# A change to a kernel

A Trainium2 kernel in Tile. Each change is traced through the code before it is run; then its result is given, and at the end why.

## The inputs

From the reference program:

~~~python
D_MODEL = 1024
BATCH = 1
SEQ = 256
DEPTH = 1
GRID_W = 64
D_MIX = D_MODEL
HEAD_DIM = 64
N_Q_HEADS = 8
N_KV_HEADS = 2
GQA_GROUP = N_Q_HEADS // N_KV_HEADS
ATTN_W = N_Q_HEADS * HEAD_DIM
KV_W = N_KV_HEADS * HEAD_DIM
LRU_W = D_MIX - ATTN_W
LRU_BLOCKS = 8
LRU_BW = LRU_W // LRU_BLOCKS
LRU_C = 8.0
CONV_W = 4
CONV_PAD_L = 2
ROPE_THETA = 10000.0
ROPE_HALF = HEAD_DIM // 2
Q_BLOCK = 128
N_EXPERTS = 32
TOP_K = 4
D_FF = D_MODEL
SWIGLU_ALPHA = 1.702
SWIGLU_LIMIT = 7.0
MOE_BLOCK = 256
NORM_EPS = 1e-5
IN_W = ATTN_W + 2 * KV_W + 2 * LRU_W
kernel_name = 'hybrid_attn_rglru_moe_encoder'
_drawn_inputs = setup_inputs
def setup_inputs(seed: int = 0) -> dict:
    key = jax.random.key(seed)
    ks = jax.random.split(key, 32)
    f32 = jnp.float32
    L = DEPTH
    def nrm(k, shape, fan_in):
        return jax.random.normal(k, shape, f32) * (fan_in ** -0.5)
    def gain(k, shape):
        return 1.0 + 0.05 * jax.random.normal(k, shape, f32)
    def bias(k, shape, s=0.01):
        return s * jax.random.normal(k, shape, f32)
    u = jax.random.uniform(ks[10], (L, 2, LRU_W), f32, minval=0.9, maxval=0.999)
    sgm = u ** (1.0 / LRU_C)
    lru_lam = jnp.log(sgm) - jnp.log1p(-sgm)
    return {
        'x': jax.random.normal(ks[0], (BATCH, SEQ, D_MODEL), f32),
        'norm1_g': gain(ks[1], (L, D_MODEL)),
        'w_in': nrm(ks[2], (L, D_MODEL, IN_W), D_MODEL),
        'q_norm_g': gain(ks[3], (L, HEAD_DIM)),
        'k_norm_g': gain(ks[4], (L, HEAD_DIM)),
        'conv_w': nrm(ks[5], (L, CONV_W, LRU_W), CONV_W),
        'conv_b': bias(ks[6], (L, LRU_W)),
        'lru_wa': nrm(ks[7], (L, 2, LRU_BLOCKS, LRU_BW, LRU_BW), LRU_BW),
        'lru_ba': bias(ks[8], (L, 2, LRU_W), 0.1),
        'lru_wi': nrm(ks[9], (L, 2, LRU_BLOCKS, LRU_BW, LRU_BW), LRU_BW),
        'lru_bi': bias(ks[11], (L, 2, LRU_W), 0.1),
        'lru_lam': lru_lam,
        'attn_out_g': gain(ks[12], (L, ATTN_W)),
        'lru_out_g': gain(ks[13], (L, LRU_W)),
        'w_out': nrm(ks[14], (L, D_MIX, D_MODEL), D_MIX),
        'norm2_g': gain(ks[15], (L, D_MODEL)),
        'w_router': nrm(ks[16], (L, D_MODEL, N_EXPERTS), D_MODEL),
        'b_router': bias(ks[17], (L, N_EXPERTS)),
        'w_gate': nrm(ks[18], (L, N_EXPERTS, D_MODEL, D_FF), D_MODEL),
        'b_gate': bias(ks[19], (L, N_EXPERTS, D_FF)),
        'w_up': nrm(ks[20], (L, N_EXPERTS, D_MODEL, D_FF), D_MODEL),
        'b_up': bias(ks[21], (L, N_EXPERTS, D_FF)),
        'w_down': nrm(ks[22], (L, N_EXPERTS, D_FF, D_MODEL), D_FF),
        'b_down': bias(ks[23], (L, N_EXPERTS, D_MODEL)),
        'final_g': gain(ks[24], (D_MODEL,)),
    }
def setup_inputs(seed=0):
    import zlib
    import numpy as np
    out = dict(_drawn_inputs(seed))
    spreads = {}
    factors = {'b_gate': 8.0, 'b_up': 23.963, 'b_down': 8.0}
    for name, (base, spread) in spreads.items():
        noise = np.random.default_rng([zlib.crc32(name.encode()), seed]).standard_normal(out[name].shape)
        drawn = base * np.exp(spread * noise) if base else spread * noise
        out[name] = __import__('jax').numpy.asarray(drawn.astype(out[name].dtype))
    for name, factor in factors.items():
        out[name] = (out[name] * factor).astype(out[name].dtype)
    return out
~~~

## The kernel

This version passes the check below.

~~~python
import math
from contextlib import ExitStack
import numpy as np
import concourse.bass as bass
import concourse.tile as tile
from concourse import mybir
from concourse.masks import make_identity
F32 = mybir.dt.float32
BF = mybir.dt.bfloat16
I32 = mybir.dt.int32
AF = mybir.ActivationFunctionType
OP = mybir.AluOpType
AX = mybir.AxisListType
PSUM = bass.MemoryType.PSUM
ET = mybir.EngineType
D = 1024
T = 256
NT = T // 128
KC = D // 128
NH = 8
NKV = 2
HD = 64
LW = 512
LC = LW // 128
E = 32
TOPK = 4
FF = 1024
IN_W = 1792
GRID_W = 64
RING = 19
LIMIT = 7.0
ALPHA = 1.702
def rope_table():
    m = HD // 4
    inv = np.float32(10000.0) ** (-np.arange(m, dtype=np.float32) / np.float32(m))
    tok = np.arange(T)
    pos = np.stack([tok // GRID_W, tok % GRID_W], 1).astype(np.float32)
    ang = (pos[:, :, None] * inv[None, None, :].astype(np.float32)).astype(np.float32)
    cs = np.stack([np.cos(ang), np.sin(ang)], 1).astype(np.float32)
    return np.ascontiguousarray(np.repeat(cs[:, :, :, None, :], 2, axis=3).reshape(T, 2, HD))
def bc(ap, shape):
    return ap.to_broadcast(shape)
def body(ctx, tc, A, out):
    nc = tc.nc
    V, S, G, PE = nc.vector, nc.scalar, nc.gpsimd, nc.tensor
    ring = ctx.enter_context(tc.tile_pool(name="ring", bufs=RING))
    cst = ctx.enter_context(tc.tile_pool(name="cst", bufs=1))
    ctx.enter_context(tc.manual_schedule())
    def slot(shape, dt=F32):
        return ring.tile(shape, dt, name="w", tag="w")
    x1 = slot([128, NT, D])
    x_d = A["x"][0].rearrange("(t p) d -> p t d", p=128)
    for t in range(NT):
        nc.sync.dma_start(x1[:, t, :], x_d[:, t, :])
    w_in_d = A["w_in"][0].rearrange("(k p) n -> p k n", p=128)
    wi = {}
    for i in (3, 4, 0, 1, 2, 5, 6):
        wi[i] = slot([128, KC, 256])
        nc.sync.dma_start(wi[i], w_in_d[:, :, i * 256:(i + 1) * 256])
    rows = [("conv_w", 16), ("conv_b", 4), ("lru_ba", 8), ("lru_bi", 8), ("lru_lam", 8),
            ("norm2_g", 8), ("attn_out_g", 4), ("lru_out_g", 4)]
    n1row = cst.tile([KC, 128], F32, name="n1row")
    nc.scalar.dma_start(n1row, A["norm1_g"][0].rearrange("(n p) -> n p", p=128))
    n1 = cst.tile([128, KC], F32, name="n1")
    prow = cst.tile([128, 128], F32, name="prow")
    G.memset(prow, 0.0)
    off = {}
    r0 = 0
    for nm, n in rows:
        a = A[nm][0]
        src = a.rearrange("(n p) -> n p", p=128) if len(a.shape) == 1 else a.rearrange("j (n p) -> (j n) p", p=128)
        nc.scalar.dma_start(prow[r0:r0 + n, :], src)
        off[nm] = r0
        r0 += n
    wr = cst.tile([128, KC, E], F32, name="wr")
    br = cst.tile([128, E], F32, name="br")
    xn2 = cst.tile([128, NT, D], F32, name="xn2")
    b3 = cst.tile([96, 2, FF], BF, name="b3")
    ident = cst.tile([128, 128], F32, name="ident")
    make_identity(nc, ident)
    magic = cst.tile([128, 20], I32, name="magic")
    V.memset(magic, 0x5F3759DF)
    ones = cst.tile([128, 128], F32, name="ones")
    V.memset(ones, 1.0)
    upper = cst.tile([128, 128], F32, name="upper")
    iota = cst.tile([128, 4, 64], F32, name="iota")
    emask = cst.tile([96, E], BF, name="emask")
    e4 = cst.tile([128, E], F32, name="e4")
    def late_constants():
        G.memset(upper, 1.0)
        G.affine_select(out=upper, in_=upper, pattern=[[1, 128]], compare_op=OP.is_gt, fill=0.0,
                        base=0, channel_multiplier=-1)
        G.iota(iota, pattern=[[1, 256]], base=1, channel_multiplier=0, allow_small_or_imprecise_dtypes=True)
        G.tensor_tensor(e4, ident[:, 0:32], ident[:, 32:64], OP.add)
        G.tensor_tensor(e4, e4, ident[:, 64:96], OP.add)
        G.tensor_copy(emask, e4[0:96])
        G.tensor_tensor(e4, e4, ident[:, 96:128], OP.add)
        nc.gpsimd.dma_start(wr, A["w_router"][0].rearrange("(k p) e -> p k e", p=128))
        nc.gpsimd.dma_start(br, A["b_router"].to_broadcast([128, E]))
    pos = cst.tile([128, NT, E], F32, name="pos")
    gates = cst.tile([128, NT, E], F32, name="gates")
    cnti = cst.tile([1, E], I32, name="cnti")
    prm = cst.tile([128, 128], F32, name="prm")
    def pcol(nm, i=0):
        return prm[:, off[nm] + i: off[nm] + i + 1]
    def pcols(nm, n, i=0):
        return prm[:, off[nm] + i: off[nm] + i + n]
    def rsqrt(pool, ss, n, scale, eps):
        v = pool.tile([128, n], F32, name=f"rs_v{n}")
        y = pool.tile([128, n], F32, name=f"rs_y{n}", bufs=4 if n < 20 else 1)
        q = pool.tile([128, n], F32, name=f"rs_q{n}")
        V.tensor_scalar(v, ss, scale, eps, op0=OP.mult, op1=OP.add)
        yi = y.bitcast(I32)
        V.tensor_scalar(yi, v.bitcast(I32), 1, None, op0=OP.logical_shift_right)
        V.tensor_tensor(yi, magic[:, :n], yi, OP.subtract)
        for _ in range(3):
            V.tensor_tensor(q, y, y, OP.mult)
            V.scalar_tensor_tensor(q, q, -0.5, v, op0=OP.mult, op1=OP.mult)
            V.scalar_tensor_tensor(y, q, 1.5, y, op0=OP.add, op1=OP.mult)
        return y
    w_out_d = A["w_out"][0].rearrange("(c k p) n -> c p k n", k=2, p=128)
    srcs = [A[n][0].rearrange("e (c k p) n -> e c p k n", k=2, p=128) for n in ("w_gate", "w_up", "w_down")]
    plan = [("o", 0, c) for c in (2, 3, 0, 1)] + [(m, e, c) for e in range(E) for m in range(3) for c in range(4)]
    loaded = {}
    def prefetch(n):
        for _ in range(n):
            m, e, c = plan.pop(0)
            s = slot([128, 2, D])
            nc.sync.dma_start(s, w_out_d[c] if m == "o" else srcs[m][e, c])
            loaded[m, e, c] = s
    def weights(m, e):
        while (m, e, 3) not in loaded:
            prefetch(1)
        return [loaded.pop((m, e, c)) for c in range(4)]
    gs = cst.tile([128, NT, 1], F32, name="gs")
    g = locals()
    front(tc, A, g)
    experts(tc, A, out, g)
def front(tc, A, g):
    nc = tc.nc
    V, S, G, PE = nc.vector, nc.scalar, nc.gpsimd, nc.tensor
    cst, slot, x1, wi = g["cst"], g["slot"], g["x1"], g["wi"]
    ident, ones, prm, prow = g["ident"], g["ones"], g["prm"], g["prow"]
    pcol, pcols, off, rsqrt = g["pcol"], g["pcols"], g["off"], g["rsqrt"]
    prefetch, weights = g["prefetch"], g["weights"]
    xn2, wr, br, b3 = g["xn2"], g["wr"], g["br"], g["b3"]
    n1 = g["n1"]
    pos, gates, cnti, upper, e4 = g["pos"], g["gates"], g["cnti"], g["upper"], g["e4"]
    with ExitStack() as ctx:
        fr = ctx.enter_context(tc.tile_pool(name="fr", bufs=1))
        pp = ctx.enter_context(tc.tile_pool(name="pf", bufs=8, space=PSUM))
        def ps(shape, dt=F32):
            return pp.tile(shape, dt, name="ps", tag="ps")
        wg = fr.tile([128, 2, 2, LC, 64], F32, name="wg")
        for kd_, nm in enumerate(("lru_wa", "lru_wi")):
            nc.gpsimd.dma_start(wg[:, kd_], A[nm][0].rearrange("d (c n) i j -> (n i) d c j", n=2))
        rope = fr.tile([128, NT, 2, HD], F32, name="rope")
        nc.gpsimd.dma_start(rope, A["rope"].rearrange("(t p) c d -> p t c d", p=128))
        qkg = fr.tile([128, 2, HD], F32, name="qkg")
        nc.gpsimd.dma_start(qkg[:, 0, :], A["q_norm_g"].to_broadcast([128, HD]))
        nc.gpsimd.dma_start(qkg[:, 1, :], A["k_norm_g"].to_broadcast([128, HD]))
        ss1 = fr.tile([128, NT], F32, name="ss1")
        xT = slot([128, KC, T])
        for t in range(NT):
            S.activation(xn2[:, t, :], x1[:, t, :], AF.Square, accum_out=ss1[:, t:t + 1])
        def x_trans(t):
            r = []
            for kg in range(2):
                p = ps([128, 4, 128])
                for k in range(4):
                    kk = kg * 4 + k
                    PE.transpose(p[:, k, :], x1[:, t, kk * 128:(kk + 1) * 128], ident)
                r.append(p)
            return r
        px = x_trans(0)
        pt = ps([128, KC])
        PE.transpose(pt, g["n1row"], ident[0:KC, 0:KC])
        V.tensor_copy(n1, pt)
        px += x_trans(1)
        for i, p in enumerate(px):
            t, kg = i // 2, i % 2
            V.tensor_tensor(xT[:, kg * 4:kg * 4 + 4, t * 128:(t + 1) * 128], p,
                            bc(n1[:, kg * 4:kg * 4 + 4, None], [128, 4, 128]), OP.mult)
        rstd1 = rsqrt(fr, ss1, NT, 1.0 / D, 1e-5)
        rbc = fr.tile([128, T], F32, name="rbc")
        bl = slot([32, 2, FF])
        nc.gpsimd.dma_start(bl[:, 0, :], A["b_gate"][0])
        nc.gpsimd.dma_start(bl[:, 1, :], A["b_up"][0])
        prefetch(4)
        xu = fr.tile([128, LC, 260], F32, name="xu")
        xc = fr.tile([128, LC, T], F32, name="xc")
        G.memset(xu, 0.0)
        g["late_constants"]()
        def proj_channel(i, h):
            p = ps([128, T])
            for k in range(KC):
                PE.matmul(p, lhsT=wi[i][:, k, h * 128:(h + 1) * 128], rhs=xT[:, k, :],
                          start=k == 0, stop=k == KC - 1)
            return p
        for c in range(LC):
            p = proj_channel(3 + c // 2, c % 2)
            if c == 0:
                pt = ps([128, 128])
                PE.transpose(pt, prow, ident)
                V.tensor_copy(prm, pt)
                pb = ps([128, NT, 128])
                for t in range(NT):
                    PE.matmul(pb[:, t, :], lhsT=bc(rstd1[:, t:t + 1], [128, 128]), rhs=ident, start=True, stop=True)
                S.activation(rbc, pb.rearrange("p a b -> p (a b)"), AF.Copy)
            V.tensor_tensor(xu[:, c, 2:2 + T], p, rbc, OP.mult)
            S.activation(xc[:, c, :], xu[:, c, 0:T], AF.Identity, scale=pcol("conv_w", c),
                         bias=pcol("conv_b", c))
            for j in range(1, 4):
                V.scalar_tensor_tensor(xc[:, c, :], xu[:, c, j:j + T], pcol("conv_w", j * LC + c),
                                       xc[:, c, :], op0=OP.mult, op1=OP.add)
        lam = pcols("lru_lam", 8)
        cc = fr.tile([128, 8], F32, name="cc")
        cch = fr.tile([128, 8], F32, name="cch")
        e1 = fr.tile([128, 8], F32, name="e1")
        e2 = fr.tile([128, 8], F32, name="e2")
        e3 = fr.tile([128, 8], F32, name="e3")
        S.activation(e1, lam, AF.Abs)
        S.activation(e1, e1, AF.Exp, scale=-1.0)
        V.tensor_scalar(e2, e1, 2.0, None, op0=OP.add)
        V.reciprocal(e2, e2)
        V.tensor_tensor(e1, e1, e2, OP.mult)
        V.tensor_tensor(e2, e1, e1, OP.mult)
        V.tensor_scalar(e3, e2, 1.0 / 17, 1.0 / 15, op0=OP.mult, op1=OP.add)
        for n in (13, 11, 9, 7, 5, 3, 1):
            V.tensor_tensor(e3, e3, e2, OP.mult)
            V.tensor_scalar(e3, e3, 1.0 / n, None, op0=OP.add)
        V.scalar_tensor_tensor(e3, e3, -8.0, e1, op0=OP.mult, op1=OP.mult)
        V.tensor_scalar(e2, lam, 0.0, 4.0, op0=OP.min, op1=OP.mult)
        V.tensor_tensor(cc, e3, e2, OP.add)
        V.tensor_scalar(cch, cc, 0.5, None, op0=OP.mult)
        hb = fr.tile([128, 16], F32, name="hb")
        V.tensor_scalar(hb, pcols("lru_ba", 16), 0.5, None, op0=OP.mult)
        tq = fr.tile([128, NT, 2, HD], F32, name="tq")
        G.tensor_scalar(qkg[:, 0, :], qkg[:, 0, :], HD ** -0.5, None, op0=OP.mult)
        for t in range(NT):
            G.tensor_tensor(tq[:, t], rope[:, t], bc(qkg[:, 0:1, :], [128, 2, HD]), OP.mult)
            G.tensor_tensor(rope[:, t], rope[:, t], bc(qkg[:, 1:2, :], [128, 2, HD]), OP.mult)
        tk = rope
        b2 = fr.tile([32, 2, FF], BF, name="b2")
        G.tensor_copy(b3[0:32], bl)
        G.tensor_tensor(bl, bl, b3[0:32], OP.subtract)
        G.tensor_copy(b2, bl)
        G.tensor_tensor(bl, bl, b2, OP.subtract)
        G.tensor_copy(b3[32:64], b2)
        G.tensor_copy(b3[64:96], bl)
        hq = slot([128, NT, 768])
        rr = slot([128, 3, 640])
        def proj_token(i):
            p = ps([128, NT, 256])
            for t in range(NT):
                for k in range(KC):
                    PE.matmul(p[:, t, :], lhsT=xT[:, k, t * 128:(t + 1) * 128], rhs=wi[i][:, k, :],
                              start=k == 0, stop=k == KC - 1)
            return p
        def evac_token(i, p):
            for t in range(NT):
                S.activation(hq[:, t, i * 256:(i + 1) * 256], p[:, t, :], AF.Copy, scale=rstd1[:, t:t + 1])
        def head_ss(lo, n, dst):
            for t in range(NT):
                S.activation(rr[:, 0, t * 256:t * 256 + n * HD], hq[:, t, lo:lo + n * HD], AF.Square)
                V.tensor_reduce(dst[:, t], rr[:, 0, t * 256:t * 256 + n * HD].rearrange("p (h d) -> p h d", d=HD),
                                axis=AX.X, op=OP.add)
        evac_token(2, proj_token(2))
        ssk = fr.tile([128, NT, NKV], F32, name="ssk")
        ssq = fr.tile([128, NT, NH], F32, name="ssq")
        kd = fr.tile([128, NT, NKV, 2, HD], F32, name="kd")
        head_ss(512, NKV, ssk)
        rk = rsqrt(fr, ssk.rearrange("p a b -> p (a b)"), NT * NKV, 1.0 / HD, 1e-6)
        for t in range(NT):
            kh = hq[:, t, 512:640].rearrange("p (h d) -> p h d", d=HD)
            V.tensor_tensor(kh, kh, bc(rk[:, t * 2:t * 2 + 2, None], [128, 2, HD]), OP.mult)
            a, b = rr[:, 1, 0:128], rr[:, 2, 0:128]
            for x_, u in ((a, 0), (b, 1)):
                V.tensor_tensor(x_.rearrange("p (h d) -> p h d", d=HD), kh, bc(tk[:, t, u:u + 1, :], [128, 2, HD]),
                                OP.mult)
            a4 = a.rearrange("p (h a f i) -> p h a f i", h=2, f=2, i=16)
            b4 = b.rearrange("p (h a f i) -> p h a f i", h=2, f=2, i=16)
            for u in range(2):
                o4 = kd[:, t, :, u].rearrange("p h (a f i) -> p h a f i", f=2, i=16)
                V.tensor_tensor(o4[..., 0, :], a4[..., 0, :], b4[..., 1, :], OP.subtract)
                V.tensor_tensor(o4[..., 1, :], a4[..., 1, :], b4[..., 0, :], OP.add)
        TH = slot([128, 2, LC, T])
        TI = slot([128, 2, LC, T])
        AA = slot([128, 2, LC, T])
        for c in range(LC):
            for d in range(2):
                p = ps([128, 2, T])
                for kd_ in range(2):
                    for n in range(2):
                        sl = slice(n * 64, n * 64 + 64)
                        PE.matmul(p[sl, kd_, :], lhsT=wg[sl, kd_, d, c, :], rhs=xc[sl, c, :], start=True, stop=True)
                j = d * LC + c
                S.activation(TH[:, d, c, :], p[:, 0, :], AF.Tanh, scale=0.5, bias=hb[:, j:j + 1])
                S.activation(TI[:, d, c, :], p[:, 1, :], AF.Tanh, scale=0.5, bias=hb[:, 8 + j:9 + j])
                S.activation(AA[:, d, c, :], TH[:, d, c, :], AF.Exp, scale=cc[:, j:j + 1], bias=cc[:, j:j + 1])
                S.activation(TH[:, d, c, :], TH[:, d, c, :], AF.Tanh, scale=cch[:, j:j + 1], bias=cch[:, j:j + 1])
        S.activation(TH, TH, AF.Sqrt, scale=-1.0)
        for d in range(2):
            V.scalar_tensor_tensor(TI[:, d], TI[:, d], 1.0, xc, op0=OP.add, op1=OP.mult)
        def rope_q(i):
            lo = i * 256
            for t in range(NT):
                src = hq[:, t, lo:lo + 256].rearrange("p (h d) -> p h d", d=HD)
                a, b = rr[:, 1, 0:256], rr[:, 2, 0:256]
                for x_, u in ((a, 0), (b, 1)):
                    V.tensor_tensor(x_.rearrange("p (h d) -> p h d", d=HD), src,
                                    bc(tq[:, t, u:u + 1, :], [128, 4, HD]), OP.mult)
                a4 = a.rearrange("p (g f i) -> p g f i", f=2, i=16)
                b4 = b.rearrange("p (g f i) -> p g f i", f=2, i=16)
                o4 = hq[:, t, lo:lo + 256].rearrange("p (g f i) -> p g f i", f=2, i=16)
                V.tensor_tensor(o4[:, :, 0, :], a4[:, :, 0, :], b4[:, :, 1, :], OP.subtract)
                V.tensor_tensor(o4[:, :, 1, :], a4[:, :, 1, :], b4[:, :, 0, :], OP.add)
        for i in range(2):
            evac_token(i, proj_token(i))
            head_ss(i * 256, 4, ssq[:, :, i * 4:i * 4 + 4])
            rope_q(i)
        rq = rsqrt(fr, ssq.rearrange("p a b -> p (a b)"), NT * NH, 1.0 / HD, 1e-6)
        prefetch(2)
        gg = slot([128, 2, LC, T])
        gx, gt = gg[:, 0], gg[:, 1]
        def gate_proj(h):
            cs = slice(2 * h, 2 * h + 2)
            for c in range(2 * h, 2 * h + 2):
                p = proj_channel(5 + h, c % 2)
                V.tensor_tensor(gx[:, c, :], p, rbc, OP.mult)
            S.activation(gt[:, cs], gx[:, cs], AF.Square)
            V.tensor_scalar(gt[:, cs], gt[:, cs], 0.044715, 1.0, op0=OP.mult, op1=OP.add)
            V.tensor_tensor(gt[:, cs], gt[:, cs], gx[:, cs], OP.mult)
            S.activation(gt[:, cs], gt[:, cs], AF.Tanh, scale=math.sqrt(2.0 / math.pi))
        qT = fr.tile([128, 4, T], F32, name="qT")
        kT = fr.tile([128, NKV, T], F32, name="kT")
        def k_trans():
            p = ps([128, NKV, NT, 128])
            for v in range(NKV):
                for t in range(NT):
                    PE.transpose(p[:, v, t, :], kd[:, t, v].rearrange("p u d -> p (u d)"), ident)
            S.activation(kT.rearrange("p a b -> p (a b)"), p.rearrange("p v a b -> p (v a b)"), AF.Copy)
        def q_trans(t):
            p = ps([128, 4, 128])
            for j in range(4):
                PE.transpose(p[:, j, :], hq[:, t, j * 128:(j + 1) * 128], ident)
            S.activation(qT[:, :, t * 128:(t + 1) * 128], p, AF.Copy)
        at = fr.tile([128, LC, 128], F32, name="at")
        mx = fr.tile([128, NT, 8], F32, name="mx")
        sm = fr.tile([128, NT, 8], F32, name="sm")
        ssa = fr.tile([128, NT], F32, name="ssa")
        mT = slot([128, KC, T])
        pso = {}
        def scores(t, v):
            pv = [ps([128, 2, T]) for _ in range(2)]
            for jj in range(2):
                for u in range(2):
                    sl = slice(u * 64, u * 64 + 64)
                    PE.matmul(pv[u][:, jj, :], lhsT=qT[sl, 2 * v + jj, t * 128:(t + 1) * 128],
                              rhs=kT[sl, v, :], start=True, stop=True)
            for u in range(2):
                V.tensor_reduce(mx[:, t, 4 * v + u:4 * v + u + 3:2], pv[u], axis=AX.X, op=OP.max)
            hs = slice(4 * v, 4 * v + 4)
            f = rq[:, t * 8 + 4 * v:t * 8 + 4 * v + 4]
            V.scalar_tensor_tensor(mx[:, t, hs], mx[:, t, hs], -1.0, f, op0=OP.mult, op1=OP.mult)
            pb = slot([128, 2, 4, T])
            for h in range(4):
                hh = 4 * v + h
                S.activation(pb[:, 0, h, :], pv[h % 2][:, h // 2, :], AF.Exp, scale=f[:, h:h + 1],
                             bias=mx[:, t, hh:hh + 1], accum_out=sm[:, t, hh:hh + 1])
            return pb
        def normalize(t, v, pb):
            hs = slice(4 * v, 4 * v + 4)
            V.reciprocal(sm[:, t, hs], sm[:, t, hs])
            for h in range(4):
                V.tensor_scalar(pb[:, 0, h, :], pb[:, 0, h, :], sm[:, t, 4 * v + h:4 * v + h + 1], None, op0=OP.mult)
        def p_trans(pb):
            pr = pb[:, 0]
            pT = pb[:, 1].rearrange("p h (kc q) -> p h kc q", kc=2)
            for hh in range(2):
                p = ps([128, 2, 2, 128])
                for h2 in range(2):
                    for kc in range(2):
                        PE.transpose(p[:, h2, kc, :], pr[:, hh * 2 + h2, kc * 128:(kc + 1) * 128], ident)
                if hh == 0:
                    V.tensor_copy(pT[:, 0:2], p)
                else:
                    S.activation(pT[:, 2:4], p, AF.Copy)
        def attend(t, v, pb):
            if t not in pso:
                pso[t] = ps([128, 4, 128])
            po = pso[t]
            pT = pb[:, 1].rearrange("p h (kc q) -> p h kc q", kc=2)
            for c in range(2):
                for kc in range(2):
                    for h2 in range(2):
                        PE.matmul(po[h2 * 64:h2 * 64 + 64, 2 * v + c, :],
                                  lhsT=hq[:, kc, 640 + v * 64:640 + v * 64 + 64],
                                  rhs=pT[:, c * 2 + h2, kc, :], start=kc == 0, stop=kc == 1)
        def attend_end(t):
            po = pso[t]
            V.tensor_tensor(mT[:, 0:4, t * 128:(t + 1) * 128], po,
                            bc(pcols("attn_out_g", 4)[:, :, None], [128, 4, 128]), OP.mult)
            S.activation(at, po, AF.Square)
            at1 = fr.tile([128, 128], F32, name="at1")
            V.tensor_reduce(at1, at.rearrange("p c q -> p q c"), axis=AX.X, op=OP.add)
            return at1
        def attend_ss(t, at1):
            p = ps([128, 1])
            PE.matmul(p, lhsT=at1, rhs=ones[:, 0:1], start=True, stop=True)
            V.tensor_copy(ssa[:, t:t + 1], p)
        k_trans()
        gate_proj(0)
        q_trans(0)
        pb00 = scores(0, 0)
        pb01 = scores(0, 1)
        q_trans(1)
        gate_proj(1)
        normalize(0, 0, pb00)
        normalize(0, 1, pb01)
        for d in range(2):
            V.scalar_tensor_tensor(TH[:, d], AA[:, d], 1.0, TH[:, d], op0=OP.add, op1=OP.mult)
            V.tensor_tensor(TI[:, d], TI[:, d], TH[:, d], OP.mult)
        p_trans(pb00)
        p_trans(pb01)
        for c in range(LC):
            V.tensor_tensor_scan(TH[:, 0, c, :], AA[:, 0, c, :], TI[:, 0, c, :], 0.0, op0=OP.mult, op1=OP.add)
            V.tensor_tensor_scan(TH[:, 1, c, ::-1], AA[:, 1, c, ::-1], TI[:, 1, c, ::-1], 0.0,
                                 op0=OP.mult, op1=OP.add)
        attend(0, 0, pb00)
        attend(0, 1, pb01)
        pb10 = scores(1, 0)
        pb11 = scores(1, 1)
        V.tensor_tensor(TH[:, 0], TH[:, 0], TH[:, 1], OP.add)
        V.scalar_tensor_tensor(gx, gt, 1.0, gx, op0=OP.add, op1=OP.mult)
        V.scalar_tensor_tensor(gx, TH[:, 0], 0.25, gx, op0=OP.mult, op1=OP.mult)
        for c in range(LC):
            S.activation(mT[:, LC + c, :], gx[:, c, :], AF.Copy, scale=pcol("lru_out_g", c))
        S.activation(gt, gx, AF.Square)
        normalize(1, 0, pb10)
        normalize(1, 1, pb11)
        at0 = attend_end(0)
        gs1 = fr.tile([128, T], F32, name="gs1")
        V.tensor_reduce(gs1, gt.rearrange("p c q -> p q c"), axis=AX.X, op=OP.add)
        wo = weights("o", 0)
        ssl = fr.tile([128, NT], F32, name="ssl")
        def out_proj(half, t, d):
            p = ps([128, 512])
            for k in range(4):
                kk = half * 4 + k
                PE.matmul(p, lhsT=mT[:, kk, t * 128:(t + 1) * 128],
                          rhs=wo[kk // 2][:, kk % 2, d * 512:(d + 1) * 512], start=k == 0, stop=k == 3)
            return p
        def out_add(p, rs, t, d):
            xs = x1[:, t, d * 512:(d + 1) * 512]
            V.scalar_tensor_tensor(xs, p, rs[:, t:t + 1], xs, op0=OP.mult, op1=OP.add)
        pl0 = [out_proj(1, 0, d) for d in range(2)]
        pl_ = ps([128, NT])
        for t in range(NT):
            PE.matmul(pl_[:, t:t + 1], lhsT=gs1[:, t * 128:(t + 1) * 128], rhs=ones[:, 0:1], start=True, stop=True)
        V.tensor_copy(ssl, pl_)
        rml = rsqrt(fr, ssl, NT, 1.0 / LW, 1e-5)
        for d in range(2):
            out_add(pl0[d], rml, 0, d)
        attend_ss(0, at0)
        p_trans(pb10)
        p_trans(pb11)
        p = out_proj(1, 1, 0)
        out_add(p, rml, 1, 0)
        attend(1, 0, pb10)
        attend(1, 1, pb11)
        at1 = attend_end(1)
        p = out_proj(1, 1, 1)
        out_add(p, rml, 1, 1)
        attend_ss(1, at1)
        rma = rsqrt(fr, ssa, NT, 1.0 / LW, 1e-5)
        ss2 = fr.tile([128, NT, 2], F32, name="ss2")
        x2T = slot([128, KC, T])
        rstd2 = [None, None]
        def x2_sq(t, d):
            S.activation(xn2[:, t, d * 512:(d + 1) * 512], x1[:, t, d * 512:(d + 1) * 512], AF.Square,
                         accum_out=ss2[:, t, d:d + 1])
        def x2_trans(t, kg):
            p = ps([128, 4, 128])
            for k in range(4):
                kk = kg * 4 + k
                PE.transpose(p[:, k, :], x1[:, t, kk * 128:(kk + 1) * 128], ident)
            return p
        def x2_evac(p, t, kg):
            V.tensor_tensor(x2T[:, kg * 4:kg * 4 + 4, t * 128:(t + 1) * 128], p,
                            bc(pcols("norm2_g", 4, kg * 4)[:, :, None], [128, 4, 128]), OP.mult)
        def x2_rstd(t):
            V.tensor_tensor(ss2[:, t, 0:1], ss2[:, t, 0:1], ss2[:, t, 1:2], OP.add)
            rstd2[t] = rsqrt(fr, ss2[:, t, 0:1], 1, 1.0 / D, 1e-5)
        pa = {}
        for t in range(NT):
            for d in range(2):
                p = out_proj(0, t, d)
                out_add(p, rma, t, d)
                x2_sq(t, d)
                if t == 1 and d == 0:
                    for kg in range(2):
                        x2_evac(x2_trans(0, kg), 0, kg)
                    x2_rstd(0)
                    S.activation(xn2[:, 0, :], x1[:, 0, :], AF.Copy, scale=rstd2[0])
                if t == 1:
                    pa[d] = x2_trans(1, d) if d == 0 else None
        pa[1] = x2_trans(1, 1)
        x2_evac(pa[0], 1, 0)
        for k in range(4):
            S.activation(x2T[:, 4 + k, 128:256], pa[1][:, k, :], AF.Copy, scale=pcol("norm2_g", 4 + k))
        x2_rstd(1)
        plt = ps([128, T])
        for kk in range(2):
            for q in range(4):
                k = kk * 4 + q
                PE.matmul(plt[q * 32:(q + 1) * 32, :], lhsT=wr[:, k, :], rhs=x2T[:, k, :],
                          start=kk == 0, stop=kk == 1)
        lgT = fr.tile([128, T], F32, name="lgT")
        S.activation(lgT, plt, AF.Copy)
        pl = ps([128, NT, E])
        for t in range(NT):
            PE.matmul(pl[:, t, :], lhsT=lgT[:, t * 128:(t + 1) * 128], rhs=e4, start=True, stop=True)
        S.activation(xn2[:, 1, :], x1[:, 1, :], AF.Copy, scale=rstd2[1])
        lg = fr.tile([128, NT, E], F32, name="lg")
        m8 = fr.tile([128, NT, 8], F32, name="m8")
        for t in range(NT):
            V.scalar_tensor_tensor(lg[:, t], pl[:, t], rstd2[t], br, op0=OP.mult, op1=OP.add)
            V.max(out=m8[:, t], in_=lg[:, t])
        sel = fr.tile([128, NT, E], F32, name="sel")
        eq = fr.tile([128, NT, E], F32, name="eq")
        pre = fr.tile([128, NT, E], F32, name="pre")
        need = fr.tile([128, NT, 1], F32, name="need")
        thr = bc(m8[:, :, TOPK - 1:TOPK], [128, NT, E])
        V.tensor_tensor(sel, lg, thr, OP.is_gt)
        V.tensor_tensor(eq, lg, thr, OP.is_equal)
        V.tensor_reduce(need, sel, axis=AX.X, op=OP.add)
        for t in range(NT):
            V.tensor_tensor_scan(pre[:, t], ones[:, 0:E], eq[:, t], 0.0, op0=OP.mult, op1=OP.add)
        V.tensor_tensor(pre, pre, bc(need, [128, NT, E]), OP.add)
        V.scalar_tensor_tensor(eq, pre, float(TOPK), eq, op0=OP.is_le, op1=OP.mult)
        V.tensor_tensor(sel, sel, eq, OP.add)
        pk = ps([128, NT, E])
        PE.matmul(pk[:, 0], lhsT=upper, rhs=sel[:, 0], start=True, stop=True)
        PE.matmul(pk[:, 1], lhsT=ones, rhs=sel[:, 0], start=True, stop=False)
        PE.matmul(pk[:, 1], lhsT=upper, rhs=sel[:, 1], start=False, stop=True)
        pc = ps([1, E])
        for t in range(NT):
            PE.matmul(pc, lhsT=ones[:, 0:1], rhs=sel[:, t], start=t == 0, stop=t == NT - 1)
        V.scalar_tensor_tensor(pos, pk, 1.0, sel, op0=OP.add, op1=OP.mult)
        V.tensor_copy(cnti, pc)
        nm = fr.tile([128, NT, 1], F32, name="nm")
        G.tensor_scalar(nm, m8[:, :, 0:1], -1.0, None, op0=OP.mult)
        for t in range(NT):
            S.activation(gates[:, t], lg[:, t], AF.Exp, bias=nm[:, t, :])
        G.tensor_tensor(gates, gates, sel, OP.mult)
def experts(tc, A, out, g):
    nc = tc.nc
    V, S, G, PE = nc.vector, nc.scalar, nc.gpsimd, nc.tensor
    slot, x1, xn2, pos, gates = g["slot"], g["x1"], g["xn2"], g["pos"], g["gates"]
    ident, ones, iota, emask, b3, cnti = g["ident"], g["ones"], g["iota"], g["emask"], g["b3"], g["cnti"]
    pcols, rsqrt, weights = g["pcols"], g["rsqrt"], g["weights"]
    with ExitStack() as ctx:
        wk = ctx.enter_context(tc.tile_pool(name="wk", bufs=1))
        pa = ctx.enter_context(tc.tile_pool(name="pa", bufs=1, space=PSUM))
        pp = ctx.enter_context(tc.tile_pool(name="pe", bufs=4, space=PSUM))
        def ps(shape):
            return pp.tile(shape, F32, name="pse", tag="pse")
        acc = [[pa.tile([128, 512], F32, name=f"acc{t}{d}") for d in range(2)] for t in range(NT)]
        xo = [wk.tile([128, KC, 64], F32, name=f"xo{b}") for b in range(3)]
        go = [wk.tile([128, 512], F32, name=f"go{b}") for b in range(3)]
        gTo = wk.tile([128, NT, 128], F32, name="gTo")
        Y = [wk.tile([128, 512], F32, name=f"Y{d}") for d in range(2)]
        n2 = bc(pcols("norm2_g", KC).rearrange("p (h c) -> p c h", h=2)[:, :, :, None], [128, 4, 2, 64])
        def select(e, b):
            sl = wk.tile([128, NT, 64], F32, name="sl", bufs=2)
            V.tensor_tensor(sl, bc(iota[:, b:b + 1, :], [128, NT, 64]),
                            bc(pos[:, :, e:e + 1], [128, NT, 64]), OP.is_equal)
            return sl
        def gather(sl, dst):
            p = ps([128, 512])
            for t in range(NT):
                for h in range(2):
                    PE.matmul(p[h * 64:h * 64 + 64, :], lhsT=sl[:, t, :], rhs=xn2[:, t, h * 512:(h + 1) * 512],
                              start=t == 0, stop=t == NT - 1)
            xr = wk.tile([128, 512], F32, name="xr")
            S.activation(xr, p, AF.Copy)
            p = ps([128, 4, 2, 64])
            for c in range(4):
                PE.transpose(p[:, c].rearrange("p a b -> p (a b)"), xr[:, c * 128:(c + 1) * 128], ident)
            V.tensor_tensor(dst.rearrange("p (h c) s -> p c h s", h=2), p, n2, OP.mult)
        def ffn1(w, xT, e, which):
            p = ps([128, 512])
            for h in range(2):
                PE.matmul(p[h * 64:h * 64 + 64, :], lhsT=bc(emask[:, e:e + 1], [96, 64]),
                          rhs=b3[:, which, h * 512:(h + 1) * 512], start=True, stop=False)
            for k in range(KC):
                for h in range(2):
                    PE.matmul(p[h * 64:h * 64 + 64, :], lhsT=xT[:, k, :],
                              rhs=w[k // 2][:, k % 2, h * 512:(h + 1) * 512], start=False, stop=k == KC - 1)
            return p
        def act_gate(p, gp):
            sg = wk.tile([128, 512], F32, name="sg")
            V.tensor_scalar(gp, p, LIMIT, None, op0=OP.min)
            S.activation(sg, gp, AF.Sigmoid, scale=ALPHA)
            V.tensor_tensor(gp, gp, sg, OP.mult)
        def act_up(p, gp):
            u = wk.tile([128, 512], F32, name="sg")
            V.tensor_scalar(u, p, LIMIT, -LIMIT, op0=OP.min, op1=OP.max)
            V.scalar_tensor_tensor(gp, u, 1.0, gp, op0=OP.add, op1=OP.mult)
        def h_trans(h, hT):
            p = ps([128, 4, 128])
            for c in range(4):
                PE.transpose(p[:, c, :], h[:, c * 128:(c + 1) * 128], ident)
            S.activation(hT, p.rearrange("p a b -> p (a b)"), AF.Copy)
        def ffn2(w, hT, flip):
            p = ps([128, 512])
            for j in range(KC):
                hf, c = j // 4, j % 4
                for q in range(2):
                    d = q ^ flip
                    PE.matmul(p[q * 64:q * 64 + 64, :], lhsT=hT[:, c * 128 + hf * 64:c * 128 + hf * 64 + 64],
                              rhs=w[j // 2][:, j % 2, d * 512:(d + 1) * 512], start=j == 0, stop=j == KC - 1)
            return p
        def overflow(cnt, fn, b=1):
            with tc.If(cnt > 64 * b, preferred_fallthrough_block=False):
                fn(b)
                if b < 3:
                    overflow(cnt, fn, b + 1)
        def prepare(e, then=None):
            sl = select(e, 0)
            if then:
                then()
            xT = wk.tile([128, KC, 64], F32, name="xT", bufs=2)
            gather(sl, xT)
            if e % 2 == 0:
                gd = wk.tile([128, NT, 2, 2, 64], F32, name="gd")
                st["gd"] = gd
            gd = st["gd"]
            for d in range(2):
                G.tensor_tensor(gd[:, :, d, (e % 2) ^ d, :], sl, bc(gates[:, :, e:e + 1], [128, NT, 64]), OP.mult)
            return xT
        def pair_weights():
            gd = st["gd"]
            p = ps([128, NT, 2, 128])
            for t in range(NT):
                for d in range(2):
                    PE.transpose(p[:, t, d, :], gd[:, t, d].rearrange("p a b -> p (a b)"), ident)
            gT = wk.tile([128, NT, 2, 128], F32, name="gT")
            S.activation(gT, p, AF.Copy)
            return gT
        def open_acc():
            for t in range(NT):
                for d in range(2):
                    PE.matmul(acc[t][d], lhsT=ident, rhs=x1[:, t, d * 512:(d + 1) * 512], start=True, stop=False)
        def add_b_down():
            bd = slot([E, D])
            nc.gpsimd.dma_start(bd, A["b_down"][0])
            gts = wk.tile([E, NT, 128], F32, name="gts")
            p = ps([E, NT, 128])
            for t in range(NT):
                PE.transpose(p[:, t, :], gates[:, t, :], ident)
            V.tensor_copy(gts, p)
            for t in range(NT):
                for d in range(2):
                    PE.matmul(acc[t][d], lhsT=gts[:, t, :], rhs=bd[:, d * 512:(d + 1) * 512], start=False, stop=False)
        st = {}
        gs = g["gs"]
        def gate_norm():
            V.tensor_reduce(gs, gates, axis=AX.X, op=OP.add)
            V.reciprocal(gs, gs)
            V.tensor_tensor(gates, gates, bc(gs, [128, NT, E]), OP.mult)
        nxt = prepare(0, gate_norm)
        for e in range(E):
            xT = nxt
            wg, wu, wd = weights(0, e), weights(1, e), weights(2, e)
            cnt = nc.values_load(cnti[:, e:e + 1], engines=(ET.PE, ET.DVE, ET.Activation), min_val=0, max_val=T)
            gp = wk.tile([128, 512], F32, name="gp")
            act_gate(ffn1(wg, xT, e, 0), gp)
            act_up(ffn1(wu, xT, e, 1), gp)
            if e % 2 == 1:
                gT = pair_weights()
            if e + 1 < E:
                nxt = prepare(e + 1)
            def ov_in(b):
                gather(select(e, b), xo[b - 1])
                act_gate(ffn1(wg, xo[b - 1], e, 0), go[b - 1])
                act_up(ffn1(wu, xo[b - 1], e, 1), go[b - 1])
                h_trans(go[b - 1], go[b - 1])
            overflow(cnt, ov_in)
            if e == 0:
                open_acc()
            if e == 2:
                add_b_down()
            hT = wk.tile([128, 512], F32, name="hT")
            h_trans(gp, hT)
            py = ffn2(wd, hT, e % 2)
            for q in range(2):
                S.activation(Y[q ^ (e % 2)][q * 64:q * 64 + 64, :], py[q * 64:q * 64 + 64, :], AF.Copy)
            def ov_out(b):
                sl = select(e, b)
                gdo = wk.tile([128, NT, 2, 64], F32, name="gdo")
                for u in range(2):
                    V.tensor_tensor(gdo[:, :, u, :], sl, bc(gates[:, :, e:e + 1], [128, NT, 64]), OP.mult)
                p = ps([128, NT, 128])
                for t in range(NT):
                    PE.transpose(p[:, t, :], gdo[:, t].rearrange("p a b -> p (a b)"), ident)
                S.activation(gTo, p, AF.Copy)
                S.activation(go[b - 1], ffn2(wd, go[b - 1], 0), AF.Copy)
                for t in range(NT):
                    for d in range(2):
                        hs = slice(d * 64, d * 64 + 64)
                        PE.matmul(acc[t][d], lhsT=gTo[hs, t, :], rhs=go[b - 1][hs, :], start=False, stop=False)
            overflow(cnt, ov_out)
            if e % 2 == 1:
                for t in range(NT):
                    for d in range(2):
                        PE.matmul(acc[t][d], lhsT=gT[:, t, d, :], rhs=Y[d], start=False, stop=e == E - 1)
            if e == E - 2:
                fg1 = slot([1, D])
                nc.scalar.dma_start(fg1, A["final_g"].rearrange("(a d) -> a d", a=1))
                fg = slot([128, 2, 512])
                for d in range(2):
                    p = ps([128, 512])
                    PE.matmul(p, lhsT=ones[0:1, :], rhs=fg1[:, d * 512:(d + 1) * 512], start=True, stop=True)
                    V.tensor_copy(fg[:, d, :], p)
        ssf = wk.tile([128, NT, 2], F32, name="ssf")
        o_d = out[0].rearrange("(t p) d -> t p d", p=128)
        for t in range(NT):
            for d in range(2):
                S.activation(xn2[:, t, d * 512:(d + 1) * 512], acc[t][d], AF.Square, accum_out=ssf[:, t, d:d + 1])
            V.tensor_tensor(ssf[:, t, 0:1], ssf[:, t, 0:1], ssf[:, t, 1:2], OP.add)
            rf = rsqrt(wk, ssf[:, t, 0:1], 1, 1.0 / D, 1e-5)
            for d in range(2):
                V.scalar_tensor_tensor(xn2[:, t, d * 512:(d + 1) * 512], acc[t][d], rf, fg[:, d, :],
                                       op0=OP.mult, op1=OP.mult)
            nc.sync.dma_start(o_d[t], xn2[:, t, :])
_INS = ["x", "norm1_g", "w_in", "q_norm_g", "k_norm_g", "conv_w", "conv_b", "lru_wa", "lru_ba", "lru_wi",
        "lru_bi", "lru_lam", "attn_out_g", "lru_out_g", "w_out", "norm2_g", "w_router", "b_router", "w_gate",
        "b_gate", "w_up", "b_up", "w_down", "b_down", "final_g"]
def build(tc, A, out):
    with ExitStack() as ctx:
        body(ctx, tc, A, out)
def kernel(**inputs):
    import concourse.bacc as _bacc
    from concourse.bass_utils import run_bass_kernel_spmd as _run
    nc = _bacc.Bacc("TRN2", target_bir_lowering=False, num_devices=1)
    arrays, A = {}, {}
    src = {n: inputs[n] for n in _INS}
    src["rope"] = rope_table()
    for name, a in src.items():
        a = np.ascontiguousarray(a)
        arrays[f"in_{name}_dram"] = a
        A[name] = nc.dram_tensor(f"in_{name}_dram", a.shape, mybir.dt.from_np(a.dtype), kind="ExternalInput").ap()
    out = nc.dram_tensor("out_0_dram", (1, T, D), F32, kind="ExternalOutput").ap()
    with tile.TileContext(nc) as tc:
        build(tc, A, out)
    r = _run(nc, [arrays], core_ids=[0])
    return r.results[0]["out_0_dram"]
~~~

## The check

Each version is built for the chip and then run in the instruction-level simulator with its race detector on. The run must end, and the outputs must be finite and agree with the reference within bounds. A version can fail by a data race, a semaphore race, a deadlock, NaN or inf, wrong values, a read of memory that it has not written, or a refusal by the build. The simulator fills memory that was never written with NaN and refuses most reads of bytes that still belong to an earlier tile. Tile gives a tile its slot at its first write; tiles of one tag take their slots in the order in which the code first writes them, while other ready work may be reordered; a deadlock over slots is found when the kernel is built. The race detector takes semaphore waits and drains, with what follows from them, as order. Queue order serves between TensorE's matmuls and transposes, except in the row-tile case below; on another engine it does not order a compute instruction's write after an earlier compute instruction's read, whatever the distance. It also counts as data races, when nothing orders them, two engines on one PSUM bank and 32-partition quadrant, reads included; two matmuls from different row tiles of one tiling mode into one bank and quadrant; and two Pool instructions in which different Q7 cores both read or both write the same 16 partitions, the cores being counted from each operand's start partition. A wait on an engine's compute instruction covers its earlier compute instructions. Most reads of SBUF or PSUM bytes last written under another tensor's name are refused, padding included.

## Change 1, to the kernel above

~~~diff
--- before.py
+++ after.py
@@ -572,12 +572,13 @@
         gTo = wk.tile([128, NT, 128], F32, name="gTo")
         Y = [wk.tile([128, 512], F32, name=f"Y{d}") for d in range(2)]
         n2 = bc(pcols("norm2_g", KC).rearrange("p (h c) -> p c h", h=2)[:, :, :, None], [128, 4, 2, 64])
+        slo = wk.tile([128, NT, 64], F32, name="slo")
         def select(e, b):
-            sl = wk.tile([128, NT, 64], F32, name="sl", bufs=2)
+            sl = slo if b else wk.tile([128, NT, 64], F32, name="sl")
             V.tensor_tensor(sl, bc(iota[:, b:b + 1, :], [128, NT, 64]),
                             bc(pos[:, :, e:e + 1], [128, NT, 64]), OP.is_equal)
             return sl
-        def gather(sl, dst):
+        def gather(sl):
             p = ps([128, 512])
             for t in range(NT):
                 for h in range(2):
@@ -585,6 +586,8 @@
                               start=t == 0, stop=t == NT - 1)
             xr = wk.tile([128, 512], F32, name="xr")
             S.activation(xr, p, AF.Copy)
+            return xr
+        def gather_trans(xr, dst):
             p = ps([128, 4, 2, 64])
             for c in range(4):
                 PE.transpose(p[:, c].rearrange("p a b -> p (a b)"), xr[:, c * 128:(c + 1) * 128], ident)
@@ -627,19 +630,11 @@
                 fn(b)
                 if b < 3:
                     overflow(cnt, fn, b + 1)
-        def prepare(e, then=None):
-            sl = select(e, 0)
-            if then:
-                then()
-            xT = wk.tile([128, KC, 64], F32, name="xT", bufs=2)
-            gather(sl, xT)
+        def combine(e, sl):
             if e % 2 == 0:
-                gd = wk.tile([128, NT, 2, 2, 64], F32, name="gd")
-                st["gd"] = gd
-            gd = st["gd"]
+                st["gd"] = wk.tile([128, NT, 2, 2, 64], F32, name="gd")
             for d in range(2):
-                G.tensor_tensor(gd[:, :, d, (e % 2) ^ d, :], sl, bc(gates[:, :, e:e + 1], [128, NT, 64]), OP.mult)
-            return xT
+                G.tensor_tensor(st["gd"][:, :, d, (e % 2) ^ d, :], sl, bc(gates[:, :, e:e + 1], [128, NT, 64]), OP.mult)
         def pair_weights():
             gd = st["gd"]
             p = ps([128, NT, 2, 128])
@@ -654,9 +649,9 @@
                 for d in range(2):
                     PE.matmul(acc[t][d], lhsT=ident, rhs=x1[:, t, d * 512:(d + 1) * 512], start=True, stop=False)
         def add_b_down():
-            bd = slot([E, D])
+            bs = slot([E, D + T])
+            bd, gts = bs[:, 0:D], bs[:, D:].rearrange("p (t q) -> p t q", t=NT)
             nc.gpsimd.dma_start(bd, A["b_down"][0])
-            gts = wk.tile([E, NT, 128], F32, name="gts")
             p = ps([E, NT, 128])
             for t in range(NT):
                 PE.transpose(p[:, t, :], gates[:, t, :], ident)
@@ -670,34 +665,22 @@
             V.tensor_reduce(gs, gates, axis=AX.X, op=OP.add)
             V.reciprocal(gs, gs)
             V.tensor_tensor(gates, gates, bc(gs, [128, NT, E]), OP.mult)
-        nxt = prepare(0, gate_norm)
-        for e in range(E):
-            xT = nxt
-            wg, wu, wd = weights(0, e), weights(1, e), weights(2, e)
-            cnt = nc.values_load(cnti[:, e:e + 1], engines=(ET.PE, ET.DVE, ET.Activation), min_val=0, max_val=T)
-            gp = wk.tile([128, 512], F32, name="gp")
-            act_gate(ffn1(wg, xT, e, 0), gp)
-            act_up(ffn1(wu, xT, e, 1), gp)
-            if e % 2 == 1:
-                gT = pair_weights()
-            if e + 1 < E:
-                nxt = prepare(e + 1)
-            def ov_in(b):
-                gather(select(e, b), xo[b - 1])
+        def pair_scatter(gT, last):
+            for t in range(NT):
+                for d in range(2):
+                    PE.matmul(acc[t][d], lhsT=gT[:, t, d, :], rhs=Y[d], start=False, stop=last)
+        def ov_gate(e, wg):
+            def fn(b):
+                gather_trans(gather(select(e, b)), xo[b - 1])
                 act_gate(ffn1(wg, xo[b - 1], e, 0), go[b - 1])
+            return fn
+        def ov_up(e, wu):
+            def fn(b):
                 act_up(ffn1(wu, xo[b - 1], e, 1), go[b - 1])
                 h_trans(go[b - 1], go[b - 1])
-            overflow(cnt, ov_in)
-            if e == 0:
-                open_acc()
-            if e == 2:
-                add_b_down()
-            hT = wk.tile([128, 512], F32, name="hT")
-            h_trans(gp, hT)
-            py = ffn2(wd, hT, e % 2)
-            for q in range(2):
-                S.activation(Y[q ^ (e % 2)][q * 64:q * 64 + 64, :], py[q * 64:q * 64 + 64, :], AF.Copy)
-            def ov_out(b):
+            return fn
+        def ov_out(e, wd):
+            def fn(b):
                 sl = select(e, b)
                 gdo = wk.tile([128, NT, 2, 64], F32, name="gdo")
                 for u in range(2):
@@ -711,11 +694,53 @@
                     for d in range(2):
                         hs = slice(d * 64, d * 64 + 64)
                         PE.matmul(acc[t][d], lhsT=gTo[hs, t, :], rhs=go[b - 1][hs, :], start=False, stop=False)
-            overflow(cnt, ov_out)
+            return fn
+        sl = select(0, 0)
+        gate_norm()
+        xT = wk.tile([128, KC, 64], F32, name="xT", bufs=2)
+        gather_trans(gather(sl), xT)
+        combine(0, sl)
+        late = None
+        for e in range(E):
+            last = e == E - 1
+            wg, wu, wd = weights(0, e), weights(1, e), weights(2, e)
+            cnt = nc.values_load(cnti[:, e:e + 1], engines=(ET.PE, ET.DVE, ET.Activation), min_val=0, max_val=T)
+            gp = wk.tile([128, 512], F32, name="gp")
+            if not last:
+                sl = select(e + 1, 0)
+            pg = ffn1(wg, xT, e, 0)
+            act_gate(pg, gp)
+            if e == 0:
+                overflow(cnt, ov_gate(e, wg))
+            act_up(ffn1(wu, xT, e, 1), gp)
             if e % 2 == 1:
-                for t in range(NT):
-                    for d in range(2):
-                        PE.matmul(acc[t][d], lhsT=gT[:, t, d, :], rhs=Y[d], start=False, stop=e == E - 1)
+                gT = pair_weights()
+            if not last:
+                xr = gather(sl)
+                combine(e + 1, sl)
+            hT = wk.tile([128, 512], F32, name="hT")
+            h_trans(gp, hT)
+            if not last:
+                xT = wk.tile([128, KC, 64], F32, name="xT", bufs=2)
+                gather_trans(xr, xT)
+            if late:
+                overflow(*late)
+            if e == 0:
+                overflow(cnt, ov_up(e, wu))
+                open_acc()
+            else:
+                def ov_in(b, e=e, wg=wg, wu=wu):
+                    ov_gate(e, wg)(b)
+                    ov_up(e, wu)(b)
+                overflow(cnt, ov_in)
+            if e % 2 == 0 and e > 0:
+                pair_scatter(gT, False)
+            if e == 2:
+                add_b_down()
+            py = ffn2(wd, hT, e % 2)
+            for q in range(2):
+                S.activation(Y[q ^ (e % 2)][q * 64:q * 64 + 64, :], py[q * 64:q * 64 + 64, :], AF.Copy)
+            late = (cnt, ov_out(e, wd))
             if e == E - 2:
                 fg1 = slot([1, D])
                 nc.scalar.dma_start(fg1, A["final_g"].rearrange("(a d) -> a d", a=1))
@@ -724,6 +749,8 @@
                     p = ps([128, 512])
                     PE.matmul(p, lhsT=ones[0:1, :], rhs=fg1[:, d * 512:(d + 1) * 512], start=True, stop=True)
                     V.tensor_copy(fg[:, d, :], p)
+        overflow(*late)
+        pair_scatter(gT, True)
         ssf = wk.tile([128, NT, 2], F32, name="ssf")
         o_d = out[0].rearrange("(t p) d -> t p d", p=128)
         for t in range(NT):
~~~

### Trace

1. The diff, hunk by hunk.
- `slo`: one persistent `wk` tile [128, 2, 64]. `select` uses it for b > 0; tag "sl" drops from bufs=2 to 1.
- `gather` is split into `gather` (returns `xr`) and `gather_trans` (takes `xr`, fills `dst`).
- `prepare` becomes `combine`, which handles only `gd`.
- `add_b_down`: `gts` moves from `wk` into one ring slot `bs` [32, 1280] beside `bd`.
- The loop is rebuilt. `ov_out(e)` is deferred as `late` into trip e+1, the pair scatter moves one trip later, and `ov_in` is split in two for e = 0.
- After the loop: `overflow(*late)` and `pair_scatter(gT, True)`.

2. Space. `slo` adds 2·64·4 = 512 B, and "sl" loses one 512 B buffer. `gts` leaves `wk` (1024 B). `bs` needs 1280·4 = 5120 B and the ring slot is 8192 B. Nothing grows.

3. Does "sl" with one buffer hang or get overwritten early? Trip e writes `sl` for e+1 before `ffn1`. The readers of the previous tile are `gather(sl)` and `combine(e, sl)`, both emitted in trip e-1, or before the loop for e = 0. The release depends only on earlier instructions. Pool's `combine(e)` waits at most on the `gd` release by `pair_weights` in trip e-1, which is emitted before it. There is no cycle.

4. `slo`: who writes it before each read? `ov_gate` and `ov_out` each call `select(e, b)` first, inside the same `If`, so the VectorE write precedes the reads by PE (`gather`) and by VectorE (`gdo`). The first write lies inside a conditional, and every read shares its write's branch. Reuse between b = 1, 2, 3 is a write after PE reads (`gather`) or VectorE reads (`gdo`) of one tile, which Tile tracks and waits on.

5. `xr`, one buffer. Trip 0: `ov_gate` allocates and consumes its `xr`, then `gather(sl)` makes the next and `gather_trans(xr, xT)` reads it. Trip 1: `gather(sl)`, `h_trans`, `gather_trans`, and only then the `If` blocks that allocate `xr` again. No old `xr` is read after a newer one is written.

6. `xT`, two buffers. Both `ffn1` calls of trip e emit before `xT` is rebound. The overflow closures use `xo`, so rebinding cannot mislead them. `gp` is read by `h_trans` in the same trip, and `hT` is read by `ffn2` before the next `h_trans`. Sound.

7. Can deferred `ov_out` find `go` overwritten? Trip 1: `late` is (cnt0, ov_out(0, wd0)), emitted before `ov_in` of e = 1. `go[0]` was last written by `ov_up(0)` in trip 0, under the same `cnt > 64*b`. Trip 1's main path never touches `go`. The final trip runs late(30), then `ov_in(31)`, and late(31) follows the loop. In trip 0 `ov_gate` writes `go` and `xo`, and `ov_up` reads both with no `ov_out` between. The closures bind `e`, `wd`, `wg`, `wu` by parameter or default, so late binding does no harm.

8. Ring slots: does holding `wd(e-1)` exhaust 19? The 12 tiles of expert e load at the top of trip e (two of expert 0's already in `front`), when the only tiles still needed by later code are these:
- trip 0: `x1` plus 12 = 13;
- trip 1: `wd0` 4 + 12 = 16;
- trip 2: 16, then `bs` makes 17;
- trip 3: `wd2` 4 + 12 = 16, with `bs` already consumed; even counted in rotation it is 17;
- trip 31: `wd30` 4 + `fg` 1 + 12 = 17, with `fg1` 18.
All are below 19. Even in strict rotation, the last tile of expert 31 is 17 places after the first of `wd30`. The slot count closes.

9. `bs` contents. The DMA writes [32, 0:1024], and `V.tensor_copy(gts, p)` fills columns 1024..1279 as [32, 2, 128]. The matmuls read just those bytes, under one tensor's name. Both operands start at partition 0 with K = 32, in SBUF. The two writers are disjoint, and the reads wait on both.

10. Count registers. `cnt` of e-1 stays live past the load of `cnt` for e, as two separate values on PE, DVE and Activation. The `If` bodies issue only on those three engines: Pool work (`combine`, the `bd` DMA) is outside. How the builder assigns registers is not printed; the code does not rewrite a value itself.

11. `gd` and `gT`. `combine(0)` writes positions (d, d) and `combine(1)` writes (d, 1^d), so [128, 2, 2, 2, 64] is complete before `pair_weights` in trip 1. In trip 1 `pair_weights` comes before `combine(2)`, which allocates the new `gd`. `gT` from trip 1 is used in trip 2, and the next is written in trip 3. The last comes from trip 31 and serves after the loop.

12. `Y`. Trip 0 writes Y[0] rows 0-63 and Y[1] rows 64-127; trip 1 writes Y[1] rows 0-63 and Y[0] rows 64-127. Trip 2 scatters before its own activations write `Y`. Row half q of Y[d] has q = d ^ (e%2), which matches `gd`'s index `(e % 2) ^ d`. There are 15 scatters at e = 2..30 and one after the loop: 16 pairs, none missed.

13. Accumulator banks. `open_acc` with start=True is in trip 0, before any late `ov_out`, scatter or `add_b_down`. The PSUM page of the Trainium skill says that a first matmul clears the bank's bits and later ones accumulate; only one such start occurs per `acc` bank, and `pse` tiles occupy other banks. The last write is the final scatter with stop=True, ahead of the Square reads.

14. Do different row tiles now meet in one bank? `ov_out` sends rows 0-63 to `acc[t][0]` and rows 64-127 to `acc[t][1]` for every e and b, so each bank sees one 64-row tile. Its neighbours there are the K = 128 `open_acc` and scatters and the K = 32 `add_b_down`, which are other tiling modes. In `pse`, the K = 96 and K = 1 operands start at partition 0 as well.

15. PSUM buffers. Four `pse` banks: `pg` is consumed by `act_gate` before the trip-0 `If`, the up, pair, gather and transpose tiles each get their reader directly after, and no tile stays open across an overflow. No wait cycle arises.

16. `gate_norm` follows `select(0, 0)` and precedes `combine(0)`, so normalised gates reach `gd`, the late `gdo` and `gts`. `st = {}` stands before the first `combine` call. `xn2` is overwritten only after the loop, past every gather.

17. The riskiest new access is the late `ov_out(e-1)` reading `go` and `wd(e-1)` one trip later. It is closed by `if late: overflow(*late)` standing before `ov_in` and by the ring count of at most 18 of 19. No fault was found; the remaining doubt is the longer life of the count registers. The forecast is that the check passes.

Verdict before the run: it passes the check (chance of passing: 88 in 100).

### Result

The version passed the check.

## Why change 1 passed

A near version deadlocked:

~~~text
DeadlockException: Deadlock detected!
Tile sl_1092 (needed by I-1091, BassTileConditionalBlock from kernel.py::628) is waiting for a slot of tag 'sl' (without tag= or offset=, a tile's tag is its name) of pool 'wk' (bufs=2); only 1 of that tag's slots is held (by sl_1066), but this control-flow block can't start until as many are free as its body uses.
[cut]
~~~

From that version to this one:

~~~diff
--- before.py
+++ after.py
@@ -573,6 +573,7 @@
         Y = [wk.tile([128, 512], F32, name=f"Y{d}") for d in range(2)]
         n2 = bc(pcols("norm2_g", KC).rearrange("p (h c) -> p c h", h=2)[:, :, :, None], [128, 4, 2, 64])
+        slo = wk.tile([128, NT, 64], F32, name="slo")
         def select(e, b):
-            sl = wk.tile([128, NT, 64], F32, name="sl", bufs=2)
+            sl = slo if b else wk.tile([128, NT, 64], F32, name="sl")
             V.tensor_tensor(sl, bc(iota[:, b:b + 1, :], [128, NT, 64]),
                             bc(pos[:, :, e:e + 1], [128, NT, 64]), OP.is_equal)
@@ -709,10 +710,10 @@
                 sl = select(e + 1, 0)
             pg = ffn1(wg, xT, e, 0)
-            if late:
-                overflow(*late)
             act_gate(pg, gp)
             if e == 0:
                 overflow(cnt, ov_gate(e, wg))
             act_up(ffn1(wu, xT, e, 1), gp)
+            if e % 2 == 1:
+                gT = pair_weights()
             if not last:
                 xr = gather(sl)
@@ -723,4 +724,6 @@
                 xT = wk.tile([128, KC, 64], F32, name="xT", bufs=2)
                 gather_trans(xr, xT)
+            if late:
+                overflow(*late)
             if e == 0:
                 overflow(cnt, ov_up(e, wu))
@@ -731,7 +734,5 @@
                     ov_up(e, wu)(b)
                 overflow(cnt, ov_in)
-            if e % 2 == 1:
-                gT = pair_weights()
-            elif e > 0:
+            if e % 2 == 0 and e > 0:
                 pair_scatter(gT, False)
             if e == 2:
~~~

The easiest place to break was the trip-0 call `overflow(cnt, ov_gate(e, wg))`. It stands after `sl = select(e + 1, 0)` and before `xr = gather(sl)` and `combine(e + 1, sl)`, so the lookahead tile is still held when the conditional block must start.

The message gives the deciding rule: a control-flow block can't start until as many slots of a tag are free as its body uses. In the near version the nested `select(e, b)` calls allocated tag `sl`. Of its two slots one was held by `sl_1066`, likely expert 1's lookahead tile. Its readers come later in the code, the block waited for more slots than the one free, and the build found the cycle. The message does not name the trip; trip 0 is likely, as the first such block.

Here `sl = slo if b else wk.tile([128, NT, 64], F32, name="sl")` sends every overflow select to a tile that exists once outside the blocks. Their bodies therefore need no `sl` slot, and one main-path buffer suffices.

The near version also ran `overflow(*late)` between `pg = ffn1(wg, xT, e, 0)` and `act_gate(pg, gp)`, with `sl` and the PSUM tile `pg` open. This version runs it after `gather_trans(xr, xT)`, when `sl`, `xr` and `pg` have had their readers. What that placement alone would do was not run.

On a chip. No chip run of this version is shown, and a pass in the simulator leaves that open.

The trace in hindsight. None of its conclusions is false. Step 4 came nearest to the deciding line: `slo` serves every select inside an `If`. Step 3 tested the single `sl` buffer only on the main path and never asked what a block must find free while the next expert's tile is held. Step 15 asked that question for the PSUM tiles and closed it; step 5 ordered `xr` correctly. Step 17 put the main risk on the late reads of `go` and `wd(e-1)`, not on block entry. Recounted: `wd30` 4, `fg1` 1, `fg` 1 and 12 weights make 18 of 19 slots, and there are 15 scatters in the loop plus one. Step 10 left register assignment open, since its code is not printed; the pass settles that the build accepts two live counts.

To carry over. When a Tile change moves a conditional block between a tile's first write and its last read, count for each tag the slots held at that point and the slots the block's body uses, nested blocks included. Together they must fit in `bufs` before the block can start, a tile both held and used by the body being counted once. Slots are not tile() calls: three nested levels each allocate `xr` here, and its one buffer was enough because none was held at block entry.
